# A change to a kernel

A Trainium2 kernel in raw Bass. Each change is traced through the code before it is run; then its result is given, and at the end why.

## The inputs

From the reference program:

~~~python
D_MODEL = 1024
BATCH = 1
SEQ = 512
DEPTH = 2
DEC_BATCH = 1
DEC_SEQ = 64
PAST_LEN = 512
CHUNK = 64
PLE_DIM = 256
HEAD_DIM = 64
NORM_EPS = 1e-6
NEG_BIG = -1e30
TINY = 1e-30
Q_BLOCK = 128
D_FF = 2816
MLA_HEADS = 6
MLA_Q_LORA = 256
MLA_KV_LORA = 128
MLA_NOPE = 64
MLA_ROPE = 32
MLA_V = 64
ROPE_BASE = 10000.0
SWA_HEADS = 6
SWA_KV_HEADS = 2
SWA_WINDOW = 128
SWA_WIN_CHUNKS = SWA_WINDOW // CHUNK
HG_HEADS = 4
HG_KEY = 64
HG_VAL = 64
MLA_IN = MLA_Q_LORA + MLA_KV_LORA + MLA_ROPE
SWA_IN = (SWA_HEADS + 2 * SWA_KV_HEADS) * HEAD_DIM
HG_IN = HG_HEADS * (2 * HG_KEY + 2 * HG_VAL)
D_IN = MLA_IN + SWA_IN + HG_IN
D_MIX = MLA_HEADS * MLA_V + SWA_HEADS * HEAD_DIM + HG_HEADS * HG_VAL
kernel_name = 'hybrid_mla_swa_hgrn2_streaming_step'
_drawn_inputs = setup_inputs
def setup_inputs(seed: int = 0) -> dict:
    key = jax.random.key(seed)
    ks = jax.random.split(key, 40)
    it = iter([ks[j] for j in range(40)])
    nrm = lambda shape, scale: jax.random.normal(next(it), shape, jnp.float32) * scale
    gain = lambda shape: 1.0 + 0.05 * jax.random.normal(next(it), shape, jnp.float32)
    return {
        'x_prompt': nrm((BATCH, SEQ, D_MODEL), 1.0),
        'x_sample': nrm((DEC_BATCH, DEC_SEQ, D_MODEL), 1.0),
        'p_prompt': nrm((DEPTH, BATCH, SEQ, PLE_DIM), 1.0),
        'p_sample': nrm((DEPTH, DEC_BATCH, DEC_SEQ, PLE_DIM), 1.0),
        'cache_mla_ckv': nrm((DEPTH, DEC_BATCH, PAST_LEN, MLA_KV_LORA), 1.0),
        'cache_mla_krope': nrm((DEPTH, DEC_BATCH, PAST_LEN, MLA_ROPE), 1.0),
        'cache_swa_k': nrm((DEPTH, DEC_BATCH, SWA_WINDOW, SWA_KV_HEADS, HEAD_DIM), 1.0),
        'cache_swa_v': nrm((DEPTH, DEC_BATCH, SWA_WINDOW, SWA_KV_HEADS, HEAD_DIM), 1.0),
        'state_hgrn': nrm((DEPTH, DEC_BATCH, HG_HEADS, HG_KEY, HG_VAL), 0.5),
        'ffn1_norm': gain((DEPTH, D_MODEL)),
        'ffn1_up': nrm((DEPTH, D_MODEL, 2 * D_FF), D_MODEL ** -0.5),
        'ffn1_down': nrm((DEPTH, D_FF, D_MODEL), D_FF ** -0.5),
        'mix_norm': gain((DEPTH, D_MODEL)),
        'w_in': nrm((DEPTH, D_MODEL, D_IN), D_MODEL ** -0.5),
        'mla_q_norm': gain((DEPTH, MLA_Q_LORA)),
        'mla_w_uq': nrm((DEPTH, MLA_Q_LORA, MLA_HEADS * (MLA_NOPE + MLA_ROPE)), MLA_Q_LORA ** -0.5),
        'mla_kv_norm': gain((DEPTH, MLA_KV_LORA)),
        'mla_w_ukv': nrm((DEPTH, MLA_KV_LORA, MLA_HEADS * (MLA_NOPE + MLA_V)), MLA_KV_LORA ** -0.5),
        'swa_sinks': nrm((DEPTH, SWA_HEADS), 0.5),
        'hg_lb_logits': nrm((DEPTH, HG_HEADS * HG_KEY), 0.5),
        'hg_out_norm': gain((DEPTH, HG_VAL)),
        'w_out': nrm((DEPTH, D_MIX, D_MODEL), D_MIX ** -0.5),
        'ffn2_norm': gain((DEPTH, D_MODEL)),
        'ffn2_up': nrm((DEPTH, D_MODEL, 2 * D_FF), D_MODEL ** -0.5),
        'ffn2_down': nrm((DEPTH, D_FF, D_MODEL), D_FF ** -0.5),
        'ple_norm': gain((DEPTH, D_MODEL)),
        'ple_gate': nrm((DEPTH, D_MODEL, D_MODEL), D_MODEL ** -0.5),
        'ple_proj': nrm((DEPTH, PLE_DIM, D_MODEL), PLE_DIM ** -0.5),
        'final_norm': gain((D_MODEL,)),
    }
def setup_inputs(seed=0):
    import zlib
    import numpy as np
    out = dict(_drawn_inputs(seed))
    spreads = {}
    factors = {'mla_q_norm': 8.0, 'swa_sinks': 8.0, 'hg_out_norm': 3.408, 'ple_norm': 4.861}
    for name, (base, spread) in spreads.items():
        noise = np.random.default_rng([zlib.crc32(name.encode()), seed]).standard_normal(out[name].shape)
        drawn = base * np.exp(spread * noise) if base else spread * noise
        out[name] = __import__('jax').numpy.asarray(drawn.astype(out[name].dtype))
    for name, factor in factors.items():
        out[name] = (out[name] * factor).astype(out[name].dtype)
    return out
~~~

## The kernel

This version passes the check below. Parts that the changes do not touch are left out, as marked.

~~~python
from contextlib import ExitStack
import numpy as np
import concourse.bass as bass
from concourse import mybir
F32 = mybir.dt.float32
F32R = mybir.dt.float32r
U8 = mybir.dt.uint8
ALU = mybir.AluOpType
ACT = mybir.ActivationFunctionType
AX = mybir.AxisListType
P = 128
DEPTH, D_MODEL, D_FF = 2, 1024, 2816
PROMPT, SAMPLE, PAST = 512, 64, 512
TOK = PROMPT + SAMPLE
HALF = TOK // 2
# ... lines 16 to 20 left out
MLA_SCALE = (NOPE + ROPE) ** -0.5
SWA_SCALE = 64 ** -0.5
# ... lines 23 to 30 left out
W_IN = ("f0", "f1", "q0", "q1", "i0", "i1", "ckv", "kr", "cq0", "cq1", "swk", "swv", "g0", "g1",
        "swq0", "swq1", "swq2", "spare")
BESIDE = {"ckv": ("V0", "V1"), "kr": ("K0", "K1"), "cq0": ("D0", "D1"), "cq1": ("L0", "L1"), "swk": ("L2", "L3"),
          "swv": ("L4", "L5"), "g0": ("L6", "L7"), "g1": ("H0", "L8"), "swq0": ("L9", "L10"),
          "swq1": ("L11", "L12"), "swq2": ("L13", "H1")}
# ... lines 36 to 43 left out
def plan():
    chunks, uses, last_use = {}, {}, []
    def use(name):
        uses[name] = len(uses)
    def chunk(name, *made):
# ... lines 49 to 51 left out
        last_use.append(len(uses) - 1)
# ... lines 53 to 61 left out
    for name in W_IN:
        if name == "spare":
            chunks[name] = len(chunks)
            last_use.append(len(uses) - 1)
# ... lines 66 to 74 left out
        if name == "g0":
            use("swv.turn")
# ... lines 77 to 79 left out
    for half in range(2):
        chunk(f"proj{half}", *(f"proj{half}.{m}" for m in range(4)))
        for m in range(4):
            chunk(f"gate{4 * half + m}")
            if half == 0 and m == 0:
                use("ple.norm")
    assert len(chunks) % W_SLOTS == 0
    return chunks, uses, last_use
CH, US, LAST = plan()
N_CH = len(CH)
# ... lines 90 to 96 stand in the diff
    pair, v = divmod(u, VARIANTS)
    return ("swa" if pair < 3 else "mla"), pair % 3, v
def unit_keys(u):
    kind, _, v = unit(u)
    if kind == "swa":
        return (128, 256, 256, 256, 192)[v]
    return (128, 256, 384, 512, PAST + SAMPLE)[v]
def unit_tiles(u):
    kind, _, v = unit(u)
    if kind == "swa":
        return ((0,), (0, 1), (1, 2), (2, 3), (4, 5))[v]
    return ((0,), (0, 1), (0, 1, 2), (0, 1, 2, 3), (4, 5, 6, 7, 8))[v]
def opens_mla_pair(u):
    return u < UNITS and u % VARIANTS == 0 and unit(u)[0] == "mla"
# ... lines 111 to 116 stand in the diff
        uses["s", u] = len(uses)
    return uses
X = score_uses()
S_USES = len(X) // 2
assert len(X) % 2 == 0
def out_tile(pair):
    return (pair + 3) % 6
class Event:
    def __init__(self, ctx, nc, name, per, seed=0):
        self.sem = ctx.enter_context(nc.semaphore(name))
        self.per, self.seed = per, seed
    def at(self, layer, count, more=0):
        return layer * self.per + (count + self.seed) + more
def hybrid_step(nc, x_t, p_t, w_all, uq, ukv, par_d, logits_d, cos_sin, ident_d, ones_d, head_ones_d, comb_d,
# ... lines 131 to 133 left out
    with ctx:
# ... lines 135 to 162 left out
        head_ones = place("head_ones", [P, P])
# ... lines 164 to 167 left out
        eps = place("eps", [P, 1])
# ... lines 169 to 187 left out
        S = place("S", [P, 2, N_HG + 2, 64])
# ... lines 189 to 197 left out
        tmp = place("tmp", [P, 2, TOK], at=hid_at)
# ... lines 199 to 229 left out
        ps = ctx.enter_context(nc.psum_tensor("ps", [P, 8, 512], F32))
        def slot(u):
            return ps[:, bank(u):bank(u) + 2, 0:HALF]
        def bank(u):
            return 2 * (u % (2 if beside_hgrn(u) else 4))
        def beside_hgrn(u):
            return US["ckv"] <= u <= US["swq2"]
        def hg_bank(name):
            return 4 + 2 * (STEPS.index(name) % 2)
        def hg_flat(name):
            b0 = hg_bank(name)
            return ps[:, b0:b0 + 2, :].rearrange("p a n -> p (a n)")
        def hg_chunks(b0, first, count):
            at = 64 * (first - 4 if first >= 4 else first)
            bank_no = b0 + (1 if first >= 4 else 0)
            return ps[:, bank_no, at:at + 64 * count]
        def blocks64(ap):
            return ap.rearrange("p (c t) -> p c t", t=HG_CHUNK)
        def halves(ap):
            return ap.rearrange("p (a n) -> p a n", a=2)
        def ev(name, per, seed=0):
            return Event(ctx, nc, name, per, seed)
# ... lines 252 to 255 left out
        drained = ev("drained", N_US, 4)
# ... lines 257 to 276 left out
        c_norm = ev("c_norm", 5)
# ... lines 278 to 287 left out
        V_ready = ev("V_ready", 2)
        kd_turned = ev("kd_turned", 2)
        kdT_ready = ev("kdT_ready", 2)
        half_made = ev("half_made", 18)
        dS_made = ev("dS_made", 2)
        S_ready = ev("S_ready", 2 * N_HG)
        lv_diff = ev("lv_diff", 24)
        lv_exp = ev("lv_exp", 12)
        lv_qk = ev("lv_qk", 24)
        A_made = ev("A_made", 14)
        A_taken = ev("A_taken", 14)
# ... lines 299 to 306 stand in the diff
        k_placed = ev("k_placed", 2)
        s_made = [ev(f"s_made{i}", S_USES) for i in range(2)]
        s_free = [ev(f"s_free{i}", 2 * S_USES, 2) for i in range(2)]
        scored = ev("scored", UNITS)
        bound_done = ev("bound_done", UNITS)
        exp_done = ev("exp_done", UNITS // 2)
        recip_done = ev("recip_done", UNITS)
        id_ready = ev("id_ready", UNITS)
        turned = ev("turned", UNITS)
        probT_ready = ev("probT_ready", UNITS)
        pv_done = ev("pv_done", UNITS)
# ... lines 318 to 327 left out
        out_flat = ps[:, 4:6, :].rearrange("p a n -> p (a n)")[:, 0:TOK]
        block = ctx.enter_context(nc.Block())
        def exp_wait(engine, layer, u):
            if unit(u)[0] == "swa":
                engine.wait_ge(exp_done.sem, exp_done.at(layer, u + 1))
            else:
                slot_wait(engine, layer, X["s", u])
        def slot_wait(engine, layer, x):
            engine.wait_ge(s_free[x % 2].sem, s_free[x % 2].at(layer, 2 * (x // 2 + 1)))
        def made_wait(engine, layer, x):
            engine.wait_ge(s_made[x % 2].sem, s_made[x % 2].at(layer, x // 2 + 1))
        def s_pair(x):
            return ps[:, 2 * (x % 2):2 * (x % 2) + 2, :]
        def s_flat(x):
            return s_pair(x).rearrange("p a n -> p (a n)")
        def by_itself(engine):
            engine.sem_inc(passed.sem, 1)
# ... lines 345 to 348 left out
        def _(sp):
# ... lines 350 to 356 left out
            with sp.Fori(0, DEPTH) as L:
# ... lines 358 to 368 left out
                sp.wait_ge(made.sem, made.at(L, US["swq2"] + 1))
# ... lines 370 to 374 left out
                sp.wait_ge(c_norm.sem, c_norm.at(L, 5))
# ... lines 376 to 378 left out
                sp.wait_ge(drained.sem, drained.at(L, US["swq2"] + 1))
# ... lines 380 to 388 left out
                by_itself(sp)
# ... lines 390 to 399 left out
        def _(act):
            act.dma_start(h[:, :, :], x_t).then_inc(x_in.sem, 16)
            act.dma_start(par[:, :], par_d[DEPTH]).then_inc(x_in.sem, 16)
            for dst, src in ((cs[:, :], cos_sin), (ident[:, :], ident_d), (ones[:, :], ones_d),
                             (head_ones[:, :], head_ones_d), (comb[:, :, :], comb_d), (dist[:, :], dist_d),
# ... lines 405 to 415 left out
            def root(layer, use, scale, out, k):
                act.wait_ge(made.sem, made.at(layer, US[use] + 1))
                act.activation(halves(out), slot(US[use]), ACT.Sqrt, bias=eps[:, 0:1], scale=scale) \
# ... lines 419 to 429 left out
            def ffn(L, f):
                for g, pairs in enumerate(FF_GROUPS):
                    c0, u0 = CH[f"{f}.{g}.up0"], US[f"{f}.{g}.up0"]
                    j0 = hid_before(f, g)
                    def two_pairs(i, c, u, tile, first):
                        for pr in range(2):
# ... lines 436 to 440 left out
                            act.wait_ge(drained.sem, drained.at(L, ug + 1, i * 4))
# ... lines 442 to 460 left out
                    for m in range(KD):
                        step(L, d0 + m)
                        act.wait_ge(drained.sem, drained.at(L, v0 + m + 1))
# ... lines 464 to 466 left out
            def mixer_inputs(L):
                for name in W_IN:
# ... lines 469 to 471 left out
                    if name == "q0":
                        act.wait_ge(drained.sem, drained.at(L, US["f1"] + 1))
                        act.activation(fx[:, :, :], fx[:, :, :], ACT.Exp, scale=-1.0).then_inc(f_exp.sem, 1)
                    if name == "i0":
                        act.wait_ge(drained.sem, drained.at(L, US["q1"] + 1))
# ... lines 477 to 492 left out
                    if name == "swq0":
                        head_out(L, 0)
                        act.wait_ge(drained.sem, drained.at(L, US["g1"] + 1))
# ... lines 496 to 498 left out
                    if name == "swv":
                        act.wait_ge(c_norm.sem, c_norm.at(L, 2))
# ... lines 501 to 505 left out
                act.wait_ge(O_out.sem, O_out.at(L, 4))
                act.activation(tmp[:, 0:2, :], hk[:, :, :], ACT.Square).then_inc(O_sq.sem, 1)
# ... lines 508 to 522 left out
            def head_out(L, j):
# ... lines 524 to 527 left out
                ins.then_inc(O_out.sem, 2)
            def project(L, pr):
                act_k, act_n, act_e, act_c, act_v = (X[i, pr] for i in "KNECV")
                values = mv[pr % 2]
                made_wait(act, L, act_k)
                act.activation(kT[0:64, 1, 0:1024], s_flat(act_k)[64:P, :], ACT.Copy) \
                   .then_inc(s_free[act_k % 2].sem, 1)
                made_wait(act, L, act_n)
                act.activation(halves(qT[0:64, 1, :]), s_pair(act_n)[64:P, :, 0:HALF], ACT.Copy) \
                   .then_inc(s_free[act_n % 2].sem, 1)
                made_wait(act, L, act_e)
                for a in range(2):
                    act.activation(kT[0:64, a, 1024:], s_pair(act_e)[64 * a:64 * a + 64, 0, 0:64], ACT.Copy)
                act.activation(values[0:64, 8, :], s_pair(act_e)[0:64, 1, 0:P], ACT.Copy) \
                   .then_inc(s_free[act_e % 2].sem, 2)
                made_wait(act, L, act_c)
                act.activation(halves(qT[64:96, 1, :]), s_pair(act_c)[96:P, :, 0:HALF], ACT.Copy) \
                   .then_inc(s_free[act_c % 2].sem, 1)
                made_wait(act, L, act_v)
                act.activation(values[:, 0:8, :].rearrange("p (a t) v -> p a (t v)", a=2), s_pair(act_v), ACT.Copy) \
                   .then_inc(s_free[act_v % 2].sem, 2)
            def softmax_exp(L, u):
                kind, pr, v = unit(u)
                b, x, nk = u % 2, X["s", u], unit_keys(u)
# ... lines 552 to 555 left out
                for a in range(1 if v == 4 else 2):
                    if kind == "swa":
                        ins = act.activation(prob[:, b, a, 0:nk + 1], score[:, b, a, 0:nk + 1], ACT.Exp,
                                             bias=stat[:, b, 2 + a:3 + a], scale=SWA_SCALE,
# ... lines 560 to 562 left out
                    elif v < 4:
                        act.activation(prob[:, b, a, 0:nk], s_pair(x)[:, a, 0:nk], ACT.Exp,
                                       bias=stat[:, b, 2 + a:3 + a], scale=MLA_SCALE,
                                       accum_out=stat[:, b, 4 + a:5 + a]).then_inc(s_free[x % 2].sem, 1)
                    else:
                        act.activation(flat[:, 0:nk], s_flat(x)[:, 0:nk], ACT.Exp, bias=stat[:, b, 2:3],
                                       scale=MLA_SCALE, accum_out=stat[:, b, 4:5]).then_inc(s_free[x % 2].sem, 2)
            def copy_t(L, u):
# ... lines 571 to 574 left out
                if v == 4:
                    act.activation(probT[0:64, u % 2, 1, 0:P], ps[0:64, 7, 0:P], ACT.Copy)
                    act.activation(probT[:, u % 2, 0, 0:P * (n - 1)], ps[:, 6, 0:P * (n - 1)], ACT.Copy) \
                       .then_inc(probT_ready.sem, 1)
                else:
                    act.activation(probT[:, u % 2, :, 0:P * n], ps[:, 6:8, 0:P * n], ACT.Copy) \
                       .then_inc(probT_ready.sem, 1)
            def outputs(L, pair):
                act.wait_ge(pv_done.sem, pv_done.at(L, VARIANTS * (pair + 1)))
                if pair == 3:
                    act.wait_ge(O_norm.sem, O_norm.at(L, 3))
                act.activation(hid_hi[:, out_tile(pair), :], out_flat, ACT.Copy).then_inc(att_hi.sem, 1)
# ... lines 587 to 596 stand in the diff
                    if u and u % VARIANTS == 0:
# ... lines 598 to 603 stand in the diff
                        softmax_exp(L, u + 3)
                    if u == HEAD_HI:
                        act.wait_ge(O_norm.sem, O_norm.at(L, 4))
                        act.activation(hid_hi[:, 6:8, :], hk[:, :, :], ACT.Copy).then_inc(O_hi.sem, 1)
                outputs(L, PAIRS - 1)
            with act.Fori(0, DEPTH) as L:
                ffn(L, "ffn1")
                mixer_inputs(L)
                attention(L)
                for m in range(KD):
                    step(L, CH[f"out{m}"])
                    act.wait_ge(drained.sem, drained.at(L, US[f"out{m}"] + 1))
# ... lines 616 to 618 left out
                for half in range(2):
                    step(L, CH[f"proj{half}"])
                    for m in range(4 * half, 4 * half + 4):
# ... lines 622 to 624 left out
                        act.wait_ge(drained.sem, drained.at(L, US[f"gate{m}"] + 1))
# ... lines 626 to 631 left out
            act.activation(halves(r[:, :]), slot(0), ACT.Sqrt, bias=eps[:, 0:1]).then_inc(root_done.sem, 1)
        @block.vector
        def _(dve):
            dve.memset(eps[:, :], EPS).then_inc(drained.sem, 4)
# ... lines 636 to 644 left out
            def inverse(layer, use, roots, out, early=None):
                dve.wait_ge(root_done.sem, root_done.at(layer, roots))
                if early is None:
                    dve.reciprocal(out, out).then_inc(drained.sem, 1)
                    dve.wait_ge(drained.sem, drained.at(layer, US[use] + 1))
# ... lines 650 to 652 left out
            def scaled(layer, u, out, more=0):
                dve.wait_ge(made.sem, made.at(layer, u + 1, more * 4))
                return dve.tensor_tensor(out, slot(u), halves(r[:, :]), ALU.mult)
# ... lines 656 to 683 left out
            def ffn(L, f):
                roots = 1 if f == "ffn1" else 5
                for g, pairs in enumerate(FF_GROUPS):
                    c0, u0 = CH[f"{f}.{g}.up0"], US[f"{f}.{g}.up0"]
                    j0 = hid_before(f, g)
                    def two_pairs(i, c, u, tile, first):
                        for pr in range(2):
# ... lines 691 to 695 left out
                            scaled(L, ug, halves(gate[:, pr, :]), i).then_inc(drained.sem, 1)
                            if not (first and pr == 0):
                                step(L, c + 2 * pr + 1, i)
                            scaled(L, ug + 1, halves(val[:, pr, :]), i) \
                                .then_inc(drained.sem, 2 if first and pr == 0 else 1)
                            j = j0 + tile + pr
                            dve.wait_ge(drained.sem, drained.at(L, ug + 2, i * 4))
# ... lines 703 to 717 left out
                    def down(m, q, i):
                        dve.wait_ge(made.sem, made.at(L, v0 + q + 1, i * 4))
                        dve.scalar_tensor_tensor(halves(h[:, m, :]), slot(v0 + q), 0.5, halves(h[:, m, :]),
                                                 ALU.mult, ALU.add).then_inc(drained.sem, 1)
# ... lines 722 to 768 left out
            def mixer_inputs(L):
                for name in W_IN:
# ... lines 771 to 789 left out
                    if name == "f1":
                        inverse(L, "mix.norm", 2, r[:, :], 2)
                        for j in range(2):
                            scaled(L, US[f"f{j}"], halves(fx[:, j, :])).then_inc(drained.sem, 1 + j)
                        continue
                    u = US[name]
                    if name[0] in "qgi":
                        dst = {"q": hq, "g": hg, "i": vT}[name[0]][:, int(name[1]), :]
                        scaled(L, u, halves(dst)).then_inc(drained.sem, 1)
                        if name == "g0":
                            turned_values(L)
                    elif name == "swv":
                        scaled(L, u, halves(swvT[:, :])).then_inc(drained.sem, 1)
                    elif name == "ckv":
                        to_parts(L, u, ckv, PROMPT + PAST)
                    elif name == "kr":
                        scaled(L, u, halves(kr[:, :])).then_inc(drained.sem, 1)
                        dve.wait_ge(drained.sem, drained.at(L, u + 1))
                        dve.tensor_tensor(kr[:, :], kr[:, :], cs[:, :], ALU.mult).then_inc(c_raw.sem, 1)
                    elif name in ("cq0", "cq1"):
                        scaled(L, u, halves(cq[:, int(name[2]), :])).then_inc(drained.sem, 1)
                    elif name == "swk":
                        inverse(L, "ckv.norm", 3, c_root[:, :])
                        for lo, hi, to in ((0, PROMPT, 0), (PROMPT, TOK, PROMPT + PAST)):
                            dve.scalar_tensor_tensor(ckv[:, to:to + hi - lo], ckv[:, to:to + hi - lo],
                                                     par[:, PAR["kv_norm"]:PAR["kv_norm"] + 1],
                                                     c_root[:, lo:hi], ALU.mult, ALU.mult).then_inc(c_norm.sem, 1)
                        to_parts(L, u, swk, PROMPT + 128)
                        dve.wait_ge(made.sem, made.at(L, US["kr.sum"] + 1))
                        dve.tensor_copy(halves(krs[64:96, :]),
                                        ps[64:96, bank(US["kr.sum"]):bank(US["kr.sum"]) + 2, 0:HALF]) \
                           .then_inc(drained.sem, 1)
                        inverse(L, "cq.norm", 4, c_root[:, :])
                        for j in range(2):
                            dve.scalar_tensor_tensor(cq[:, j, :], cq[:, j, :],
                                                     par[:, PAR["q_norm"] + j:PAR["q_norm"] + j + 1],
                                                     c_root[:, :], ALU.mult, ALU.mult).then_inc(c_norm.sem, 1)
                    else:
                        scaled(L, u, halves(swq[:, int(name[3]), :])).then_inc(drained.sem, 1)
                dve.tensor_scalar(sink8[:, :], par[:, PAR["sink"]:PAR["sink"] + 6], 1 / SWA_SCALE, None, ALU.mult) \
                   .then_inc(c_norm.sem, 1)
                take(L, 2 * LEVELS - 1)
            def to_parts(L, u, dst, sample_at):
                dve.wait_ge(made.sem, made.at(L, u + 1))
                dve.tensor_tensor(dst[:, 0:HALF], ps[:, bank(u), 0:HALF], r[:, 0:HALF], ALU.mult)
                dve.tensor_tensor(dst[:, HALF:PROMPT], ps[:, bank(u) + 1, 0:PROMPT - HALF],
                                  r[:, HALF:PROMPT], ALU.mult)
                dve.tensor_tensor(dst[:, sample_at:sample_at + SAMPLE], ps[:, bank(u) + 1, PROMPT - HALF:HALF],
                                  r[:, PROMPT:], ALU.mult).then_inc(drained.sem, 1)
            def turned_values(L):
                u = US["swv.turn"]
                dve.wait_ge(made.sem, made.at(L, u + 1))
                dve.tensor_copy(swv[:, 0:4, :], ps[:, bank(u), :].rearrange("p (b k) -> p b k", b=4))
                dve.tensor_copy(swv[0:64, 5, :], ps[0:64, bank(u) + 1, 0:P]).then_inc(drained.sem, 1)
# ... lines 844 to 891 left out
            def take(L, n):
                j, lv = divmod(n, LEVELS)
                dve.wait_ge(A_made.sem, A_made.at(L, n + 1))
                b0 = hg_bank(f"L{n}")
                if lv:
                    dve.wait_ge(A_taken.sem, A_taken.at(L, n))
                    by_itself(dve)
                for first, count in ((0, 4), (4, 5)):
                    src, dst = blocks64(hg_chunks(b0, first, count)), A[:, j, first:first + count, :]
                    if lv == 0:
                        ins = dve.tensor_tensor(dst, src, diag[:, :].unsqueeze(1).to_broadcast([P, count, HG_CHUNK]),
                                                ALU.mult)
                    else:
                        ins = dve.copy_predicated(dst, mask[:, lv - 1, :].unsqueeze(1)
                                                  .to_broadcast([P, count, HG_CHUNK]), src)
                ins.then_inc(A_taken.sem, 1)
            def head_norm(L, u):
# ... lines 909 to 915 stand in the diff
                    dve.scalar_tensor_tensor(flat(hk[:, :, :]), flat(hk[:, :, :]),
                                             par[:, PAR["hg_out"]:PAR["hg_out"] + 1], flat(tmp[:, :, :]),
                                             ALU.mult, ALU.mult).then_inc(O_norm.sem, 1)
                if u == HEAD_NORM[3]:
                    dve.wait_ge(O_norm.sem, O_norm.at(L, 3))
                    dve.tensor_tensor(hk[:, :, :], hk[:, :, :], hg[:, :, :], ALU.mult).then_inc(O_norm.sem, 1)
                if u == HEAD_HI + 1:
                    dve.wait_ge(O_hi.sem, O_hi.at(L, 1))
                    dve.tensor_tensor(hid_lo[:, 6:8, :], hk[:, :, :], hid_hi[:, 6:8, :].bitcast(F32),
                                      ALU.subtract).then_inc(O_lo.sem, 1)
            def project(L, pr):
                rot, dve_k, dve_n, dve_c = (X[i, pr] for i in "RKNC")
                made_wait(dve, L, rot)
                dve.tensor_tensor(halves(tq[:, :]), s_pair(rot)[:, :, 0:HALF], halves(cs[:, :]), ALU.mult) \
                   .then_inc(s_free[rot % 2].sem, 2)
                made_wait(dve, L, dve_k)
                dve.tensor_copy(kT[0:64, 0, 0:1024], s_flat(dve_k)[0:64, :]).then_inc(s_free[dve_k % 2].sem, 1)
                made_wait(dve, L, dve_n)
                dve.tensor_copy(halves(qT[0:64, 0, :]), s_pair(dve_n)[0:64, :, 0:HALF]) \
                   .then_inc(s_free[dve_n % 2].sem, 1)
                made_wait(dve, L, dve_c)
                dve.tensor_copy(halves(qT[64:96, 0, :]), s_pair(dve_c)[64:96, :, 0:HALF]) \
                   .then_inc(s_free[dve_c % 2].sem, 1)
            def bound(L, u):
                kind, pr, v = unit(u)
                b, x, nk = u % 2, X["s", u], unit_keys(u)
                made_wait(dve, L, x)
                if kind == "swa":
                    for a in range(2):
# ... lines 945 to 955 left out
                        dve.scalar_tensor_tensor(score[rows, b, at, 0:nk], dist[rows, k0:k0 + nk],
                                                 -slope / SWA_SCALE, s_pair(x)[rows, a, 0:nk],
                                                 ALU.mult, ALU.add).then_inc(s_free[x % 2].sem, 1)
                    slot_wait(dve, L, x)
# ... lines 960 to 962 left out
                else:
                    n, src = 2, s_pair(x)[:, :, 0:nk]
                dve.reduce_max(stat[:, b, 0:n], src, AX.X).then_inc(scored.sem, 1)
# ... lines 966 to 968 left out
            def invert(L, u):
                b, n = u % 2, 1 if unit(u)[2] == 4 else 2
                exp_wait(dve, L, u)
                dve.reciprocal(stat[:, b, 6:6 + n], stat[:, b, 4:4 + n]).then_inc(recip_done.sem, 1)
                if u >= 2:
                    dve.wait_ge(turned.sem, turned.at(L, u - 1))
                dve.wait_ge(recip_done.sem, recip_done.at(L, u + 1))
                dve.tensor_tensor(scaled_id[:, b, 0:n, :], ident[:, :].unsqueeze(1).to_broadcast([P, n, P]),
                                  stat[:, b, 6:6 + n].unsqueeze(2).to_broadcast([P, n, P]), ALU.mult) \
                   .then_inc(id_ready.sem, 1)
            def outputs(L, pair):
                dve.wait_ge(att_hi.sem, att_hi.at(L, pair + 1))
                dve.tensor_tensor(hid_lo[:, out_tile(pair), :], out_flat,
                                  hid_hi[:, out_tile(pair), :].bitcast(F32), ALU.subtract).then_inc(att_lo.sem, 1)
            def attention(L):
                bound(L, 0)
                bound(L, 1)
                invert(L, 0)
                invert(L, 1)
                bound(L, 2)
                for u in range(UNITS):
                    if u and u % VARIANTS == 0:
# ... lines 991 to 1000 stand in the diff
                ffn(L, "ffn1")
                mixer_inputs(L)
                attention(L)
                for m in range(KD):
                    step(L, CH[f"out{m}"])
                    u = US[f"out{m}"]
                    dve.wait_ge(made.sem, made.at(L, u + 1))
                    dve.tensor_tensor(halves(h[:, m, :]), slot(u), halves(h[:, m, :]), ALU.add) \
                       .then_inc(drained.sem, 1)
                    if m:
# ... lines 1011 to 1016 left out
                for half in range(2):
                    step(L, CH[f"proj{half}"])
                    for m in range(4):
                        u = US[f"proj{half}.{m}"]
                        dve.wait_ge(made.sem, made.at(L, u + 1))
                        dve.tensor_copy(halves(pp[:, m, :]), slot(u)).then_inc(drained.sem, 1)
                    for m in range(4 * half, 4 * half + 4):
# ... lines 1024 to 1028 left out
                        scaled(L, u, halves(gate[:, m % 2, :])).then_inc(drained.sem, 1 + last)
# ... lines 1030 to 1044 left out
        def _(pool):
# ... lines 1046 to 1062 left out
            with pool.Fori(0, DEPTH) as L:
                squares(L, 0, lambda t: pool.wait_ge(drained.sem, drained.at(L, US[f"ffn1.2.down{t}"] + 1)),
                        "ffn1.norm")
                pool.wait_ge(made.sem, made.at(L, US["mix.norm"] + 1))
                pool.wait_ge(drained.sem, drained.at(L, US["ckv"] + 1))
# ... lines 1068 to 1070 left out
                for j, dst in enumerate((sq, cq1_sq)):
                    pool.wait_ge(drained.sem, drained.at(L, US[f"cq{j}"] + 1))
                    pool.tensor_tensor(dst[:, :], cq[:, j, :], cq[:, j, :], ALU.mult).then_inc(c_sq.sem, 1)
                pool.wait_ge(drained.sem, drained.at(L, US["swq2"] + 1))
                by_itself(pool)
# ... lines 1076 to 1079 left out
                squares(L, 1, lambda t: pool.wait_ge(drained.sem, drained.at(L, US[f"out{t}"] + 1)), "cq.norm")
                squares(L, 2, lambda t: pool.wait_ge(drained.sem, drained.at(L, US[f"ffn2.2.down{t}"] + 1)),
# ... lines 1082 to 1084 left out
        def _(pe):
            pe.sem_inc(made.sem, made.seed)
            for parity in range(2):
                pe.sem_inc(s_free[parity].sem, 2)
# ... lines 1089 to 1091 left out
            def free(layer, u, more=0):
                slots = 2 if beside_hgrn(u) else 4
                pe.wait_ge(drained.sem, drained.at(layer, u + 1 - slots, more * 4))
            def dense(n, u, src_hi, src_lo, kts, w_at=lambda k: k * P, wait=None):
                s = n % W_SLOTS
                for k in kts:
# ... lines 1098 to 1100 left out
                    for i, (w, m) in enumerate(((wh, src_hi), (wh, src_lo), (wl, src_hi))):
                        for c in range(2):
                            ins = pe.matmul(ps[:, bank(u) + c, 0:HALF], w, m[:, k, c * HALF:(c + 1) * HALF],
                                            start=(k == kts[0] and i == 0), stop=(k == kts[-1] and i == 2))
                return ins
            def norm(layer, use, acc_count):
# ... lines 1107 to 1109 left out
                for c in range(2):
                    ins = pe.matmul(ps[:, bank(u) + c, 0:HALF], ones[:, :], acc[:, c * HALF:(c + 1) * HALF],
# ... lines 1112 to 1144 left out
            def mixer_inputs(L):
                for name in W_IN:
# ... lines 1147 to 1158 left out
                    if name == "swk":
# ... lines 1160 to 1162 left out
                        for c in range(2):
                            ins = pe.matmul(ps[0:96, bank(u) + c, 0:HALF], comb[0:64, 0, 0:96],
                                            kr[0:64, c * HALF:(c + 1) * HALF], start=True, stop=True)
                        ins.then_inc(made.sem, 1)
                        small_sum(L, "cq.norm", [sq[:, :], cq1_sq[:, :]], ones[:, :], c_sq.at(L, 4))
                    if name == "g0":
                        u = US["swv.turn"]
                        free(L, u)
                        pe.wait_ge(drained.sem, drained.at(L, US["swv"] + 1))
                        by_itself(pe)
# ... lines 1173 to 1175 left out
            def turn_blocks(src, b0):
                for b, (t0, tn) in enumerate(BLOCKS):
                    ins = pe.transpose(ps[0:tn, b0 + b // 4, P * (b % 4):P * (b % 4) + P], src[:, t0:t0 + tn],
                                       ident[:, :])
                return ins
            def small_sum(L, use, srcs, lhs, count):
# ... lines 1182 to 1184 left out
                for i, src in enumerate(srcs):
                    for c in range(2):
                        ins = pe.matmul(ps[:, bank(u) + c, 0:HALF], lhs, src[:, c * HALF:(c + 1) * HALF],
                                        start=(i == 0), stop=(i == len(srcs) - 1))
                ins.then_inc(made.sem, 1)
            def hgrn(L, name):
                kind, n = name[0], int(name[1:])
                b0 = hg_bank(name)
                if kind == "V":
                    pe.wait_ge(drained.sem, drained.at(L, US["i1"] + 1))
                    by_itself(pe)
                    turn_blocks(vT[:, n, :], b0).then_inc(V_turned.sem, 1)
                if kind == "K":
                    pe.wait_ge(V_ready.sem, V_ready.at(L, n + 1))
                    pe.wait_ge(kd_ready.sem, kd_ready.at(L, 1))
                    turn_blocks(kd[:, n, :], b0).then_inc(kd_turned.sem, 1)
                if kind == "D":
                    pe.wait_ge(kdT_ready.sem, kdT_ready.at(L, n + 1))
                    by_itself(pe)
# ... lines 1204 to 1209 stand in the diff
                    by_half(L, 9 * n + 8, lambda a, rows, c: heads(n, b0, rows, c)).then_inc(O_made.sem, 1)
            def by_half(L, at, half):
                for step_no in range(2):
                    parts = [range(0, 4), range(4, N_HG)]
                    if step_no:
                        parts.reverse()
                        pe.wait_ge(half_made.sem, half_made.at(L, half_count(at)))
                        by_itself(pe)
                    for i in range(5):
                        for a in range(2):
# ... lines 1220 to 1228 left out
            def hg_out(b0, rows, c):
                return hg_chunks(b0, c, 1)[rows, :]
            def state_parts(j, b0, rows, c):
                return pe.matmul(hg_out(b0, rows, c), kdT[rows, j, c, :], V[rows, j, c, :], start=True, stop=True)
            def level(L, n, b0):
# ... lines 1234 to 1241 left out
                elif n == LEVELS + 2:
                    pe.wait_ge(O_out.sem, O_out.at(L, 2))
                else:
                    pe.wait_ge(A_taken.sem, A_taken.at(L, n if n == LEVELS + 1 else n - 1))
                by_itself(pe)
                def half(a, rows, c):
                    t = slice(64 * c, 64 * c + 64)
                    return pe.matmul(hg_out(b0, rows, c), k[rows, t], q[rows, t], start=True, stop=True)
                by_half(L, 9 * j + 1 + lv, half).then_inc(A_made.sem, 1)
            def heads(j, b0, rows, c):
                out = hg_out(b0, rows, c)
                ins = pe.matmul(out, V[rows, j, c, :], A[rows, j, c, :], start=True, stop=(c == 0))
                if c:
                    state = S[rows, j, c - 1 if c < N_HG - 1 else S_SAMPLE, :]
                    ins = pe.matmul(out, state, qG[rows, j, 64 * c:64 * c + 64], start=False, stop=True)
                return ins
# ... lines 1258 to 1267 stand in the diff
            def project(L, pr):
                if pr == 0:
                    pe.wait_ge(k_placed.sem, k_placed.at(L, 2))
                    pe.wait_ge(late_in.sem, late_in.at(L, late_in.per))
                wk, wv = ukv_w[:, pr, 0:P], ukv_w[:, pr, P:2 * P]
                def query(x, cols):
                    b0 = take_slot(L, x)
                    for k in range(2):
                        for c in range(2):
                            ins = pe.matmul(ps[:, b0 + c, 0:HALF], uq_w[:, k, pr, cols],
                                            cq[:, k, c * HALF:(c + 1) * HALF], start=(k == 0), stop=(k == 1))
                    ins.then_inc(s_made[x % 2].sem, 1)
                query(X["R", pr], slice(0, P))
                x = X["K", pr]
                b0 = take_slot(L, x)
                for c in range(2):
                    ins = pe.matmul(ps[:, b0 + c, :], wk, ckv[:, 512 * c:512 * c + 512], start=True, stop=True)
                ins.then_inc(s_made[x % 2].sem, 1)
                query(X["N", pr], slice(P, 2 * P))
                x = X["E", pr]
                b0 = take_slot(L, x)
                pe.matmul(ps[:, b0, 0:64], wk, ckv[:, 1024:], start=True, stop=True)
                pe.matmul(ps[0:64, b0 + 1, 0:P], ckv[:, 1024:], wv, start=True, stop=True) \
                    .then_inc(s_made[x % 2].sem, 1)
                x = X["C", pr]
                b0 = take_slot(L, x)
                for c in range(2):
                    ins = pe.matmul(ps[:, b0 + c, 0:HALF], comb[:, 1, :], tq[:, c * HALF:(c + 1) * HALF],
                                    start=True, stop=True)
                ins.then_inc(s_made[x % 2].sem, 1)
                x = X["V", pr]
                b0 = take_slot(L, x)
                for t in range(8):
                    ins = pe.matmul(ps[:, b0 + t // 4, 128 * (t % 4):128 * (t % 4) + 128],
                                    ckv[:, 128 * t:128 * t + 128], wv, start=True, stop=True)
                ins.then_inc(s_made[x % 2].sem, 1)
            def scores(L, u):
                kind, pr, v = unit(u)
                x, nk = X["s", u], unit_keys(u)
                t0, nq = BLOCKS[v]
                b0 = take_slot(L, x)
                by_itself(pe)
                for a in range(2):
                    if kind == "swa":
                        rows = slice(64 * a, 64 * a + 64)
                        k0 = (0, 0, 128, 256, 512)[v]
                        q, keys = swq[rows, pr, t0:t0 + nq], swk[rows, k0:k0 + nk]
                        to = slice(64 * a, 64 * a + 64) if v == 4 else slice(0, P)
                        ins = pe.matmul(ps[to, b0 + a, 0:nk], q, keys, start=True, stop=True)
                        continue
                    q = qT[0:100, a, t0:t0 + nq]
                    if v < 4:
                        ins = pe.matmul(ps[:, b0 + a, 0:nk], q, kT[0:100, a, 0:nk], start=True, stop=True)
                        continue
                    to = slice(64 * a, 64 * a + 64)
                    pe.matmul(ps[to, b0, 0:512], q, kT[0:100, a, PROMPT:PROMPT + 512], start=True, stop=True)
                    ins = pe.matmul(ps[to, b0 + 1, 0:nk - 512], q, kT[0:100, a, PROMPT + 512:PROMPT + nk],
                                    start=True, stop=True)
                ins.then_inc(s_made[x % 2].sem, 1)
# ... lines 1327 to 1332 stand in the diff
                flat = prob[:, u % 2, :, :].rearrange("p a n -> p (a n)")
                for i in range(len(tiles)):
                    if v == 4:
                        last = i == len(tiles) - 1
                        kn = 64 if last else P
                        to = ps[0:64, 7, 0:P] if last else ps[:, 6, P * i:P * i + P]
                        ins = pe.matmul(to, flat[:, P * i:P * i + kn], scaled_id[:, u % 2, 0, :], start=True, stop=True)
                        continue
                    for a in range(2):
                        ins = pe.matmul(ps[:, 6 + a, P * i:P * i + P], prob[:, u % 2, a, P * i:P * i + P],
                                        scaled_id[:, u % 2, a, :], start=True, stop=True)
                ins.then_inc(turned.sem, 1)
            def weigh(L, u):
# ... lines 1346 to 1349 left out
                by_itself(pe)
                tiles = unit_tiles(u)
                for i, t in enumerate(tiles):
                    last = i == len(tiles) - 1
                    kn = 64 if v == 4 and last else P
                    for a in range(2):
                        rows = slice(64 * a, 64 * a + 64)
                        values = (swv if kind == "swa" else mv[pr % 2])[0:kn, t, rows]
                        if v == 4:
                            src = probT[0:kn, u % 2, 1 if last else 0, (0 if last else P * i) + 64 * a:
                                        (0 if last else P * i) + 64 * a + 64]
                            to = ps[rows, 5, 0:64]
                        else:
                            src, to = probT[:, u % 2, a, P * i:P * i + P], ps[rows, 4, P * v:P * v + P]
# ... lines 1364 to 1385 stand in the diff
                ffn(L, "ffn1")
                mixer_inputs(L)
                attention(L)
                mixed = (3, 4, 5, 6, 7, 0, 1, 2)
                assert US["out0"] % 4 != 2
                def split(k):
                    if k == mixed[0]:
                        pe.wait_ge(att_lo.sem, att_lo.at(L, PAIRS - 1))
                        pe.wait_ge(O_lo.sem, O_lo.at(L, 1))
                    if k == mixed[-1]:
# ... lines 1396 to 1417 left out
            pe.wait_ge(drained.sem, DEPTH * N_US + 1)
            for c in range(2):
                ins = pe.matmul(ps[:, c, 0:HALF], ones[:, :], acc[:, c * HALF:(c + 1) * HALF],
# ... lines 1421 to 1468 left out
def _constants():
# ... lines 1470 to 1479 left out
    head_ones = np.kron(np.eye(2), np.full((64, 64), 1 / 64)).astype(np.float32)
# ... lines 1481 to 1494 left out
    return dict(cos_sin=cos_sin, ident_d=np.eye(P, dtype=np.float32),
                ones_d=np.full((P, P), 1 / D_MODEL, np.float32), head_ones_d=head_ones, comb_d=comb,
# ... lines 1497 to 1558 left out
~~~

## The check

Each version is built for the chip and then run in the instruction-level simulator with its race detector on. The run must end, and the outputs must be finite and agree with the reference within bounds. A version can fail by a data race, a semaphore race, a deadlock, NaN or inf, wrong values, a read of memory that it has not written, or a refusal by the build. The simulator fills memory that was never written with NaN and refuses most reads of bytes that still belong to an earlier tile. The race detector takes semaphore waits and drains, with what follows from them, as order. Queue order serves between TensorE's matmuls and transposes, except in the row-tile case below; on another engine it does not order a compute instruction's write after an earlier compute instruction's read, whatever the distance. It also counts as data races, when nothing orders them, two engines on one PSUM bank and 32-partition quadrant, reads included; two matmuls from different row tiles of one tiling mode into one bank and quadrant; and two Pool instructions in which different Q7 cores both read or both write the same 16 partitions, the cores being counted from each operand's start partition. A wait on an engine's compute instruction covers its earlier compute instructions. Most reads of SBUF or PSUM bytes last written under another tensor's name are refused, padding included.

## Change 1, to the kernel above

~~~diff
--- before.py
+++ after.py
@@ -90,7 +90,7 @@
 PAD_US = -len(US) % 4
 N_US = len(US) + PAD_US
 PAIRS, VARIANTS = 6, 5
-HEAD_NORM, HEAD_HI = (15, 16, 18, 19), 21
+MEAN_SQUARES, HEAD_NORM, HEAD_HI = 8, (15, 16, 18, 19), 21
 UNITS = PAIRS * VARIANTS
 PIECES = ("R", "K", "N", "E", "C", "V")
 def unit(u):
@@ -111,6 +111,9 @@
 def score_uses():
     uses = {}
     for u in range(UNITS):
+        if u == MEAN_SQUARES + 3:
+            for j in range(2):
+                uses["M", j] = len(uses)
         if opens_mla_pair(u):
             for piece in PIECES:
                 uses[piece, unit(u)[1]] = len(uses)
@@ -299,8 +302,6 @@
         O_made = ev("O_made", 2)
         O_out = ev("O_out", 4)
         O_sq = ev("O_sq", 1)
-        O_ms = ev("O_ms", 1)
-        O_root = ev("O_root", 2)
         O_norm = ev("O_norm", 4)
         O_hi = ev("O_hi", 1)
         O_lo = ev("O_lo", 1)
@@ -587,10 +588,6 @@
             def attention(L):
                 softmax_exp(L, 0)
                 softmax_exp(L, 1)
-                act.wait_ge(O_ms.sem, O_ms.at(L, 1))
-                for j in range(2):
-                    act.activation(halves(tmp[:, j, :]), ps[:, 4 + 2 * j:6 + 2 * j, 0:HALF], ACT.Sqrt,
-                                   bias=eps[:, 0:1]).then_inc(O_root.sem, 1)
                 copy_t(L, 0)
                 softmax_exp(L, 2)
                 for u in range(UNITS):
@@ -598,6 +595,12 @@
                         outputs(L, u // VARIANTS - 1)
                     if u + 1 < UNITS:
                         copy_t(L, u + 1)
+                    if u == MEAN_SQUARES:
+                        for j in range(2):
+                            x = X["M", j]
+                            made_wait(act, L, x)
+                            act.activation(halves(tmp[:, j, :]), s_pair(x)[:, :, 0:HALF], ACT.Sqrt,
+                                           bias=eps[:, 0:1]).then_inc(s_free[x % 2].sem, 2)
                     if opens_mla_pair(u + 3):
                         project(L, unit(u + 3)[1])
                     if u + 3 < UNITS:
@@ -909,7 +912,7 @@
                 flat = lambda t: t.rearrange("p a n -> p (a n)")
                 if u in HEAD_NORM[0:2]:
                     j = HEAD_NORM.index(u)
-                    dve.wait_ge(O_root.sem, O_root.at(L, j + 1))
+                    slot_wait(dve, L, X["M", j])
                     dve.reciprocal(tmp[:, j, :], tmp[:, j, :]).then_inc(O_norm.sem, 1)
                 if u == HEAD_NORM[2]:
                     dve.wait_ge(O_norm.sem, O_norm.at(L, 2))
@@ -991,10 +994,10 @@
                         outputs(L, u // VARIANTS - 1)
                     if opens_mla_pair(u + 3):
                         project(L, unit(u + 3)[1])
+                    if u + 2 < UNITS:
+                        invert(L, u + 2)
                     if u + 3 < UNITS:
                         bound(L, u + 3)
-                    if u + 2 < UNITS:
-                        invert(L, u + 2)
                     head_norm(L, u)
                 outputs(L, PAIRS - 1)
             with dve.Fori(0, DEPTH) as L:
@@ -1204,6 +1207,11 @@
                     by_half(L, 9 * n, lambda a, rows, c: state_parts(n, b0, rows, c)).then_inc(dS_made.sem, 1)
                 if kind == "L":
                     level(L, n, b0)
+                if name == "H1":
+                    pe.wait_ge(drained.sem, drained.at(L, US["swq2"] + 1))
+                    by_itself(pe)
+                    scores(L, 0)
+                    scores(L, 1)
                 if kind == "H":
                     pe.wait_ge(A_taken.sem, A_taken.at(L, LEVELS * (n + 1)))
                     by_itself(pe)
@@ -1258,10 +1266,12 @@
             def mean_squares(L):
                 pe.wait_ge(O_sq.sem, O_sq.at(L, 1))
                 for j in range(2):
+                    x = X["M", j]
+                    b0 = take_slot(L, x)
                     for c in range(2):
-                        ins = pe.matmul(ps[:, 4 + 2 * j + c, 0:HALF], head_ones[:, :],
+                        ins = pe.matmul(ps[:, b0 + c, 0:HALF], head_ones[:, :],
                                         tmp[:, j, c * HALF:(c + 1) * HALF], start=True, stop=True)
-                ins.then_inc(O_ms.sem, 1)
+                    ins.then_inc(s_made[x % 2].sem, 1)
             def take_slot(L, x):
                 pe.wait_ge(s_free[x % 2].sem, s_free[x % 2].at(L, 2 * (x // 2)))
                 return 2 * (x % 2)
@@ -1327,6 +1337,8 @@
             def turn(L, u):
                 v, tiles = unit(u)[2], unit_tiles(u)
                 pe.wait_ge(id_ready.sem, id_ready.at(L, u + 1))
+                if u == 0:
+                    pe.wait_ge(O_out.sem, O_out.at(L, 4))
                 if u:
                     pe.wait_ge(probT_ready.sem, probT_ready.at(L, u))
                 by_itself(pe)
@@ -1364,22 +1376,20 @@
                         ins = pe.matmul(to, values, src, start=(i == 0), stop=last)
                 ins.then_inc(pv_done.sem, 1)
             def attention(L):
-                pe.wait_ge(drained.sem, drained.at(L, US["swq2"] + 1))
-                by_itself(pe)
-                scores(L, 0)
-                scores(L, 1)
-                mean_squares(L)
-                pe.wait_ge(O_root.sem, O_root.at(L, 2))
-                by_itself(pe)
+                scores(L, 2)
                 turn(L, 0)
-                scores(L, 2)
                 for u in range(UNITS):
-                    if u + 1 < UNITS:
+                    opens = opens_mla_pair(u + 3)
+                    if opens and u + 1 < UNITS:
                         turn(L, u + 1)
-                    if opens_mla_pair(u + 3):
+                    if u == MEAN_SQUARES:
+                        mean_squares(L)
+                    if opens:
                         project(L, unit(u + 3)[1])
                     if u + 3 < UNITS:
                         scores(L, u + 3)
+                    if not opens and u + 1 < UNITS:
+                        turn(L, u + 1)
                     weigh(L, u)
             pe.wait_ge(const_in.sem, 16 * 9)
             with pe.Fori(0, DEPTH) as L:
~~~

### Trace

1. The diff, hunk by hunk.
 - Constant `MEAN_SQUARES` = 8.
 - `score_uses` adds ("M",0) and ("M",1) ahead of unit 11, which renumbers X and S_USES.
 - Events `O_ms` and `O_root` are removed.
 - ACT `attention`: the two Sqrt move from before the loop to trip u = 8, after `copy_t(L, u + 1)`. They read `s_pair(x)` and increment `s_free` by 2.
 - DVE `head_norm`: `O_root` wait becomes `slot_wait` on M.
 - DVE loop: `invert(u + 2)` now precedes `bound(u + 3)`.
 - PE `hgrn`: `scores(0)` and `scores(1)` move ahead of H1's matmuls, with the `drained` wait.
 - PE `mean_squares`: banks 4-7 are replaced by slots from `take_slot`, with `s_made` increments.
 - PE `turn(0)`: waits `O_out` 4.
 - PE `attention`: `scores(2)` comes before `turn(0)`. In the loop, `turn(u + 1)` moves behind `scores(u + 3)` unless an MLA pair opens, and `mean_squares` runs at u = 8.

2. Numbering of X. s0..s10 take 0..10, M0 = 11, M1 = 12, s11 = 13, s12 = 14, s13 = 15, s14 = 16, then six pieces 17..22 and s15 = 23. The total is 30 + 18 + 2 = 50, which is even, so S_USES = 25. `s_free` has 50 per layer and seed 2, supplied by `pe.sem_inc(s_free[parity].sem, 2)`. Each M use adds 2 from one Sqrt, like every other use, so the layer totals close.

3. Can the early `scores(0)` and `scores(1)` stop PE before H1? They need `drained` at swq2 + 1, given by DVE's `scaled(...)` for swq2, which needs swq2's matmuls. H1 is the last step beside swq2. The dispatch line for steps is left out (1173-1175 or nearby); the printed tail of the PE loop is consistent with steps following the dense products. DVE reaches `take(L, 2 * LEVELS - 1)` without needing scores, so H1's `A_taken` wait is met. Banks 0-3 are drained by that same wait, and slot waits for x = 0 and 1 are met by the seed. No cycle appears in the printed lines.

4. Banks 4-7 after H1. STEPS itself is left out; in the order of BESIDE, H1 would be number 21, banks 6-7, and L13 number 20, banks 4-5. `turn(0)` writes banks 6-7 and waits `O_out` 4, the second `head_out`, whose increment sits on its last copy. `weigh` writes banks 4-5; L13's reader is `take(13)`, awaited through `A_taken` 14 before H1. The removed `O_root` wait protected the mean squares in these banks, and they are no longer there.

5. Does the earlier score traffic expose H1's inputs? `bound(0)` can now write `score` while H1 still reads A, V, S and qG, since `s_made` for s0 precedes H1. Whether those buffers share bytes depends on placements left out, so nothing follows from this.

6. The DVE swap. Before the loop DVE has done bound 0, 1, 2 and invert 0, 1. At u = 0, `invert(2)` waits for the exponential of unit 2, which ACT issues before its loop after `copy_t(0)`. That needs `turn(0)`, which PE issues after `scores(2)`. `scores(2)`, x = 2, waits for s0 freed by `bound(0)`. `turn(0)` needs `id_ready` 1 from `invert(0)`. This closes. At u = 7, `invert(9)` needs softmax 9, issued by ACT at u = 6 after `copy_t(7)`; `turn(7)` is at PE trip 6. It closes too.

7. An ordinary trip of PE, u = 7: `scores(10)`, x = 10, waits `s_free[0]` for x = 8, freed by `bound(8)` at DVE trip 5. Then `turn(8)` and `weigh(7)` follow. ACT at trip 7 runs `copy_t(8)` and then `softmax_exp(10)`. Putting the turn behind the scores is harmless here, because DVE frees the slot without ACT's current trip.

8. Trip u = 8 on PE. `opens_mla_pair(11)` is false, so `turn(9)` is not issued first. `mean_squares` waits `O_sq`, which ACT gave in `mixer_inputs`. M0, x = 11, waits for x = 9, freed by `bound(9)`; M1, x = 12, waits for x = 10, freed by `bound(10)` at DVE trip 7. Both are issued and `s_made` rises. Next is `scores(11)`, x = 13: `take_slot` waits `s_free[1].at(L, 12)`, which in layer 0 is 14. The seed 2 plus x = 1, 3, 5, 7, 9 gives 12. The last 2 must come from M0's Sqrt.

9. Trip u = 8 on ACT. The order is `if u + 1 < UNITS: copy_t(L, u + 1)` and only then `if u == MEAN_SQUARES:`. So `copy_t(9)` precedes the Sqrt that frees M0. `copy_t(9)` copies banks 6-7 as filled by `turn(9)`. Its wait stands in 571-574, left out, but a copy of that product needs `turned` at 10 for the passing version to be ordered. Is `turn(9)` issued earlier on any path? `turn(0)` is before the loop and trip u issues only `turn(u + 1)`; trip 8 is the sole place for `turn(9)`, and there it stands after `scores(11)`.

10. The circle is therefore: PE `scores(11)` waits for M0 to be freed; ACT's Sqrt stands behind `copy_t(9)` on its queue; `copy_t(9)` waits for `turn(9)`; `turn(9)` stands behind `scores(11)` on PE. The Trainium skill's PSUM page calls ScalarE's queue strict FIFO, and its TensorE page allows only weight loads to be pulled ahead, so neither queue steps around the blocked instruction. DVE cannot help: `invert(10)` passes, then `bound(11)` waits `s_made` of s11.

11. Remaining places. `slot_wait` for M0 expects 12 and for M1 expects 14 counts without seed, which match six uses of parity 1 and seven of parity 0. ACT writes `tmp[:, j]` only after `made_wait` on M j, so PE's read is over. `outputs(3)` still waits `O_norm` 3 before reusing tiles. At u = 12, 17 and 22 the pair opens and the turn goes first, so `project` on ACT is not caught in the same circle.

12. Weighing: the possible overlap in step 5 rests on unseen placements. The circle in step 10 arises in layer 0 at trip 8 on every schedule; its one unseen element is the wait inside `copy_t`, which its data requires. The forecast is that the run stops with PE and ACT waiting on each other.

Verdict before the run: it deadlocks (chance of passing: 4 in 100).

### Result

The version failed with a data race.

~~~text
RaceCondition: Single-core race (core 0)
READ(sink8_75) without proper synchronization with prior op WRITE(sink8_75) which is DVE instruction #386, but this READ is only synchronized with DVE instructions through #384.
Prior Instruction I-3369 : DVE TensorScalarPtr out=[dt.float32@sink8_75_set:[[6, 128], [1, 6]]] in=[dt.float32@par_60_set+36:[[42, 128], [1, 6]], 8] op0=AluOpType.mult reverse0=False op1=AluOpType.bypass reverse1=False apply_transpose=False is_tensor_scalar_addr=False is_scalar_tensor_tensor=False is_tensor_tensor_scan=False negate_second_output=False  update:S[c_norm]++1
Current Instruction I-3382 : DVE TensorCopy wait:S[s_made0]>=R[DVE_tmp_3379] out=[dt.float32@score_85_set+128:[[1028, 128], [257, 2]]] in=[dt.float32@sink8_75_set:[[6, 128], [3, 2]]] 
~~~

## Trying a fix

The message names two DVE instructions: TensorScalarPtr #386, `mixer_inputs`' last write of `sink8`, updating `c_norm`, and `bound(L, 0)`'s TensorCopy, which waits only for `s_made0`. Before, `scores(L, 0)` followed H1's wait for `A_taken` 14, an increment of `take(L, 2 * LEVELS - 1)`, issued after the write, so `s_made` carried that order. The new H1 hunk puts `scores(L, 0)` behind `drained` at swq2 only; DVE is then covered through #384. The repair must restore the order on DVE: waiting for `A_taken` 14 before `bound(L, 0)` covers the write and the take, while PE keeps its early scores. Separately, steps 8 to 10 establish a deadlock behind this race: `scores(L, 11)` needs M0's Sqrt, queued behind `copy_t(L, 9)`. Moving the Sqrt block ahead of that copy opens it.

~~~diff
--- before.py
+++ after.py
@@ -594,6 +594,4 @@
                     if u and u % VARIANTS == 0:
                         outputs(L, u // VARIANTS - 1)
-                    if u + 1 < UNITS:
-                        copy_t(L, u + 1)
                     if u == MEAN_SQUARES:
                         for j in range(2):
@@ -602,4 +600,6 @@
                             act.activation(halves(tmp[:, j, :]), s_pair(x)[:, :, 0:HALF], ACT.Sqrt,
                                            bias=eps[:, 0:1]).then_inc(s_free[x % 2].sem, 2)
+                    if u + 1 < UNITS:
+                        copy_t(L, u + 1)
                     if opens_mla_pair(u + 3):
                         project(L, unit(u + 3)[1])
@@ -985,4 +985,5 @@
                                   hid_hi[:, out_tile(pair), :].bitcast(F32), ALU.subtract).then_inc(att_lo.sem, 1)
             def attention(L):
+                dve.wait_ge(A_taken.sem, A_taken.at(L, 2 * LEVELS))
                 bound(L, 0)
                 bound(L, 1)
~~~

`A_taken` reaches 14 through L13, which PE issues before H1, so the DVE wait closes no circle and covers #386. At trip 8 the Sqrt needs only slots freed by `bound(L, 9)` and `bound(L, 10)`; M0 then frees `scores(L, 11)`, and `turn(L, 9)` follows. No count changes. The main risk is step 5's: `score` or `stat` may share bytes with inputs that H1 still reads, on placements left out. That keeps the chance moderate. Chance of passing: 66 in 100.

The patched version passed the check.

The run confirms the order for `sink8` and, for this check, clears the overlap feared in step 5; the patched version was not run on a chip. The wait cures the race but adds more order than the reported pair needs: it also places `bound(L, 0)` after the take. "The repair must restore the order on DVE" is false: PE could wait for `c_norm` 5 before `scores(L, 0)`. "needs only slots" omits `O_sq`. No run tested the Sqrt move alone.

## Why change 1 failed

The deciding rule is the check's: order must come from a semaphore wait or a drain and what follows from them, even between two instructions of one engine other than TensorE. Before the change, H1's wait `A_taken.at(L, LEVELS * (n + 1))` protected the copy, although it was written for H1's own operands.

On a chip the stale read is unlikely. The Trainium skill's VectorE page reports stale same-engine reads without a semaphore, but says one intervening DVE op removes them; `take` issues two here. Not run on a chip.

The trace in hindsight. Step 3 quoted the drain by swq2's `scaled(...)` and tested the early `scores(0)` only for a hang and for its banks. Step 5 asked what `bound(0)` may write too early, never what it reads. No step visited `dve.tensor_scalar(sink8[:, :], ...)`, printed between that drain and `take(L, 2 * LEVELS - 1)`.

The printed code pointed there: the exponential reads `score[:, b, a, 0:nk + 1]`, one column more than `bound`'s printed write `0:nk`, so a sink column must come from somewhere, and no printed DVE line waited for `c_norm` 5.

The circle of steps 8 to 10 holds on recount: `scores(11)` needs 14 where 12 are present. It still rests on the wait inside `copy_t`, whose line is left out. It lies at trip 8, after `bound(0)`, so the race is met first, and step 12's forecast that the run stops in the circle was wrong. The hang was not run. The patched version lacks it: the Sqrt block stands ahead of `copy_t(L, u + 1)`.

To carry over. When a producer moves ahead of a wait, list every earlier read and write that the wait covered for those who wait on the producer's semaphore, including the waiting engine's own. When forecasting which fault the check reports first, rank a hang in a late trip below an unordered access before it.
